# A change to a kernel

A Trainium2 kernel in raw Bass. Each change is traced through the code before it is run; then its result is given, and at the end why.

## The inputs

From the reference program:

~~~python
D_MODEL = 1024
BATCH = 1
SEQ = 256
DEPTH = 1
GRID_W = 64
N_MEM = 256
EPS = 1e-6
ATT_HEADS = 8
ATT_KV_HEADS = 2
ATT_HEAD_DIM = 64
ATT_WIDTH = ATT_HEADS * ATT_HEAD_DIM
KV_WIDTH = ATT_KV_HEADS * ATT_HEAD_DIM
ROPE_THETA = 10000.0
Q_BLOCK = 128
SGU_GROUPS = 4
SGU_WIDTH = 512
SGU_GROUP_CH = SGU_WIDTH // SGU_GROUPS
SGU_CHUNK = 128
IN_COLS = ATT_WIDTH + 2 * KV_WIDTH + 2 * SGU_WIDTH + 2 * D_MODEL
X_HEADS = 4
X_HEAD_DIM = 128
X_WIDTH = X_HEADS * X_HEAD_DIM
N_GROUPS = 4
EXPERTS_PER_GROUP = 4
N_EXPERTS = N_GROUPS * EXPERTS_PER_GROUP
TOP_K = 2
D_EXPERT = 512
DEPTH_2 = 2
N_MIXERS = 2
SB_HEADS = 16
SB_HEAD_DIM = D_MODEL // SB_HEADS
RET_HEADS = 8
RET_QK_DIM = D_MODEL // RET_HEADS
RET_V_DIM = 2 * RET_QK_DIM
RET_CHUNK = 128
ROPE_BASE = 10000.0
N_EXPERTS_2 = 16
EXPERTS_PER_GROUP_2 = N_EXPERTS_2 // N_GROUPS
D_EXPERT_2 = D_MODEL // 2
N_SB = (DEPTH_2 + 1) // 2
N_RET = DEPTH_2 // 2
DEEPNORM_ALPHA = (2 * DEPTH_2) ** 0.25
LN_EPS = 1e-5
def setup_inputs(seed=0):
    out = dict(first_inputs(seed))
    for name, value in second_inputs(seed + 1).items():
        if name != "x":
            out[name + "_2"] = value
    return out
def setup_inputs(seed=0):
    import zlib
    import numpy as np
    out = dict(_drawn_inputs(seed))
    spreads = {}
    factors = {'b_rg': 2.683, 'ret_gn_g_2': 8.0, 'router_b_2': 8.0}
    for name, (base, spread) in spreads.items():
        noise = np.random.default_rng([zlib.crc32(name.encode()), seed]).standard_normal(out[name].shape)
        drawn = base * np.exp(spread * noise) if base else spread * noise
        out[name] = __import__('jax').numpy.asarray(drawn.astype(out[name].dtype))
    for name, factor in factors.items():
        out[name] = (out[name] * factor).astype(out[name].dtype)
    return out
~~~

## The kernel

This version passes the check below. Parts that the changes do not touch are left out, as marked.

~~~python
from contextlib import ExitStack
import concourse.bass as bass
import numpy as np
from concourse import mybir
F32 = mybir.dt.float32
F32R = mybir.dt.float32r
I32 = mybir.dt.int32
U32 = mybir.dt.uint32
ALU = mybir.AluOpType
ACT = mybir.ActivationFunctionType
AX = mybir.AxisListType.X
P = 128
SEQ = 256
NT = SEQ // P
D = 1024
KC = D // P
# ... lines 17 to 23 stand in the diff
PER = 3
EPS_RMS = 1e-6
EPS_LN = 1e-5
ALPHA = 4.0 ** 0.25
ATT_SCALE = 64.0 ** -0.5
X_SCALE = 128.0 ** -0.5
BIG = 1e30
C_ID, C_NEGU, C_NEG1, C_CAUSAL, C_NEGMASK, C_PREFIX, C_ONES, C_SLOT = [i * P for i in range(8)]
# ... lines 32 to 34 left out
C_OFF = C_EXP + 16
C_PICK = C_OFF + 3
# ... lines 37 to 69 left out
def build(nc, A, out, stop, final_ready):
    ctx = ExitStack()
    def sb(name, shape, dt=F32):
        return ctx.enter_context(nc.sbuf_tensor(name, shape, dt))
    sems = {}
    def S(name):
        if name not in sems:
            sems[name] = ctx.enter_context(nc.semaphore(name))
        return sems[name]
    ring_lo = sb("ring_lo", [P, DRING, PAN])
    with nc.sbuf_tensor("ring_hi", [P, RING - DRING, PAN], F32) as ring_hi:
# ... lines 81 to 89 left out
    def slot(r):
        return ring_lo[:, r, :] if r < DRING else ring_hi[:, r - DRING, :]
    X = sb("X", [P, NT, D])
    with nc.sbuf_tensor("hT", [P, KC, SEQ], F32) as hT:
# ... lines 94 to 97 left out
    with nc.sbuf_tensor("Z", [P, 12288], F32) as Z:
        pass
    with nc.sbuf_tensor("Z_before_SELP", [P, 2560], F32):
        with nc.sbuf_tensor("SELP", [P, NT, 2 * P], F32R) as SELP:
            pass
    ROH, ROL = sb("ROH", [P, KC, SEQ], F32R), sb("ROL", [P, KC, SEQ], F32R)
    sb("Z_low", [P, ZR - 2 * KC * SEQ])
# ... lines 105 to 114 stand in the diff
    VT = sb("VT", [P, 2, 96])
    ADA = sb("ADA", [P, 96])
    GMOE = sb("GMOE", [P, KC])
    ADAB = sb("ADAB", [P, 2, 2, KC])
# ... lines 119 to 130 stand in the diff
    POS = sb("POS", [P, NT], I32)
    POSF = sb("POSF", [P, NT])
# ... lines 133 to 144 left out
    def cst(at, n=P, rows=slice(0, P)):
        return CST[rows, at:at + n]
# ... lines 147 to 154 left out
    def claim(pe, key, pool):
        b = POOLS[pool][turn[pool] % 4]
        turn[pool] += 1
        if uses[b]:
            pe.wait_ge(drained[b], uses[b])
        uses[b] += 1
        assert key not in where, key
        where[key] = (b, uses[b])
        return ps[:, b, :]
    def fill(ins, key):
        ins.then_inc(filled[where[key][0]], 1)
    def result(eng, key):
        b, k = where[key]
        eng.wait_ge(filled[b], k)
        return ps[:, b, :]
    def drain(ins, key):
        ins.then_inc(drained[where[key][0]], 1)
# ... lines 172 to 178 left out
    ada = [A["ada_w_2"][s // 2, s % 2] for s in range(4)]
    w_in, w_ckv, sbw, rtw = A["w_in"][0], A["w_ckv"][0], A["sb_w_in_2"][0], A["ret_w_in_2"][0]
    stream = [(("ckv", j), k8(w_ckv, 512 * j)) for j in range(2)]
    IN = [("q", 0, 512), ("kv", 512, 256), ("su", 768, 512), ("sv", 1280, 512), ("ga0", 1792, 512),
# ... lines 183 to 190 stand in the diff
    stream += [(("cq", 0), k8(A["w_cq"][0], 0)), (("co", 0), k4(A["w_co"][0], 0))]
    stream += [(("moe", 0), None)]
    stream += [(("sb", j), k8(sbw, 512 * j)) for j in range(6)]
    stream += [(("sb_out", j), k4(A["sb_w_out_2"][0], 512 * j)) for j in range(2)]
    stream += [(("moe", 1), None)]
    stream += [(("ret", j), k8(rtw, 512 * j)) for j in range(12)]
    stream += [(("ret_out", j), k4(A["ret_w_out_2"][0], 512 * j)) for j in range(4)]
    stream += [(("moe", 2), None)]
# ... lines 199 to 205 left out
    place, count, user, turn_d = {}, [0] * RING, [None] * RING, 0
    split_no = {}
    last_split = None
    for key, src in stream:
        for j in range(1 if src else PER * NE):
# ... lines 211 to 219 left out
            place[key, j] = (r, count[r], before)
            user[r] = (key, j)
        if src and key[0] not in DIRECT:
            split_no[key] = len(split_no)
            last_split = key
# ... lines 225 to 231 stand in the diff
        assert taken[progress[0]] == key, (taken[progress[0]], key)
        progress[0] += 1
        r, landed_at, _ = place[key, 0]
        pe.wait_ge(landed[r], landed_at)
        w = stream[order.index(key)][1][1]
        return slot(r)[:, 0:w].rearrange("p (c n) -> p c n", n=n)
# ... lines 238 to 248 left out
    MVV = DM[:, 1024:2048].rearrange("p (t n) -> p t n", t=NT)
# ... lines 250 to 255 left out
    GQT, GKT, GV = zv(10496, 4, SEQ), zv(11520, 2, SEQ), zv(12032, NT, P)
# ... lines 257 to 277 left out
    XEP = [x.rearrange("p (c s) -> p c s", s=P) for x in XEP]
# ... lines 279 to 285 stand in the diff
    SELT = RT[:, 64:96].rearrange("p (t e) -> p t e", t=NT)
    RKX = RT[:, 96:98]
    B_XG, B_TR, B_GU, B_Y = 4, 5, 6, 7
    def m(L, name):
        return S(f"m{L}_{name}")
# ... lines 291 to 294 left out
    def wait_pair(eng, L, name, v):
# ... lines 296 to 301 stand in the diff
            return nc.tensor.matmul(o, l, r, start=start, stop=stop, skip_group_check=True)
        def transposes(key, src, chunks):
            for j in range((chunks + 1) // 2):
                o = claim(pe, (key, j), "B")
# ... lines 306 to 328 left out
        def project(key, n=512):
# ... lines 330 to 355 left out
        def out_project(key, panels, at=0):
# ... lines 357 to 381 left out
        def ada_columns(n, o, row, ones):
            if to_moe(n):
                r = slice(64 * (n % 2), 64 * (n % 2) + 64)
                by8 = row.rearrange("p (i c) -> p c i", c=KC)
                for c in range(KC):
                    ins = mm(o[r, c:c + 1], by8[:, c, :], ones, True, True)
            else:
# ... lines 389 to 414 stand in the diff
                pe.wait_ge(drained[b], uses[b])
            for _ in range(n):
                mm(ps[:, b, :], ident, CST[:, 0:512], True, True)
        pe.wait_ge(S("cst_in"), 16)
        pe.wait_ge(S("vec_in"), 16 * 7)
        for i in range(2):
            o = claim(pe, ("vec", i), "B")
# ... lines 422 to 439 left out
        for nme, _, w in IN:
            project(("in", nme), w)
        def attention(tag, heads, q_at, k_at, v_at, half, fillers):
            def scores(h):
                o = claim(pe, (tag, "s", h), "B")
                for t in range(NT):
                    ins = mm(o[:, t * SEQ:(t + 1) * SEQ], q_at(h)[:, t * P:(t + 1) * P], k_at(h), t == 0, t == NT - 1)
                fill(ins, (tag, "s", h))
            def turn_probs(h):
                pe.wait_ge(S(f"{tag}_probs"), h + 1)
                o = claim(pe, (tag, "p", h), "B")
                pr = prob_buf[tag][h % 2]
                for c in range(2):
                    for t in range(NT):
                        ins = nc.tensor.transpose(o[:, c * SEQ + t * P:c * SEQ + (t + 1) * P],
                                                  pr[:, t, c * P:(c + 1) * P], ident)
                fill(ins, (tag, "p", h))
            def values(h):
                read(pe, (tag, "p", h))
                o = claim(pe, (tag, "v", h), "A")
                pt = probT_buf[tag][h % 2]
                rows = slice(64 * (h % 2), 64 * (h % 2) + 64) if half else slice(0, P)
                for c in range(2):
                    ins = mm(o[rows, 0:SEQ], v_at(h, c), pt[:, c * SEQ:(c + 1) * SEQ], c == 0, c == 1)
                fill(ins, (tag, "v", h))
            scores(0)
            for h in range(heads):
# ... lines 467 to 478 stand in the diff
        turned("gq", 4)
        turned("gk", 2)
        for t in range(NT):
            read(pe, (("in", "kv"), t))
# ... lines 483 to 489 stand in the diff
            o = claim(pe, ("sgu", t), "A")
            for g in range(4):
                ins = mm(o[:, g * P:(g + 1) * P], WST[:, g, :], SV[:, t, g * P:(g + 1) * P], True, True)
# ... lines 493 to 497 left out
            read(pe, ("g", "v", h))
# ... lines 499 to 509 stand in the diff
        turned("xc", KC)
        project_T(("cq", 0))
        for f in range(2):
            read(pe, (("cq", 0), f))
            read(pe, (("ckv", 0), f))
# ... lines 515 to 525 stand in the diff
                o = claim(pe, ("gate", s, h), "B")
                fill(mm(o, cst(C_ONES), GB[:, h * 512:(h + 1) * 512], True, True), ("gate", s, h))
        def moe(L):
# ... lines 529 to 542 left out
            acc = [claim(pe, ("y", L, i), "A") for i in range(4)]
# ... lines 544 to 549 left out
            mm(acc[3], YH[0][:, 0:P], YH[0], True, False).then_inc(m(L, "x_gu"), 1)
# ... lines 551 to 622 left out
            def expert(e, i, a, first, final):
# ... lines 624 to 631 left out
                for j in range(2):
                    pe.wait_ge(landed[s[j]], 16 * i + at[j])
# ... lines 634 to 655 left out
                pe.wait_ge(landed[s[2]], 16 * i + at[2])
# ... lines 657 to 691 left out
            expert(NE - 1, NE // 2 - 1, 1, False, True)
# ... lines 693 to 699 stand in the diff
            pe.wait_ge(S("x_ready"), 1)
            transposes("sbx", lambda t, c: X[:, t, c * P:(c + 1) * P], KC)
            keep_warm(4)
# ... lines 703 to 713 stand in the diff
            gate_rows(0)
            def logits(tag, j, stop):
                o = [claim(pe, (tag, 2 * j + k), "B") for k in range(2)]
                rows = [slice(64 * k, 64 * k + 64) for k in range(2)]
                for k in range(2):
                    mm(o[k][:, 0:256], SKT[rows[k], j, 0:P], SQT[rows[k], j, :], True, stop)
                for k in range(2):
# ... lines 721 to 728 stand in the diff
            def accumulate(h):
                pe.wait_ge(S("sp"), h + 1)
                o = ps[:, where[("z2", h)][0], :]
                e = SE[:, h, :]
                mm(o[:, 0:256], cst(C_NEGU), e[:, 0:256], False, False)
                mm(o[:, 256:384], cst(C_NEGU), e[:, 256:384], False, False)
                mm(o[:, 128:256], cst(C_NEG1), e[:, 256:384], False, False)
# ... lines 736 to 755 left out
            sb_values(7)
# ... lines 757 to 763 stand in the diff
            pe.wait_ge(S("x_ready"), 3)
            transposes("rx", lambda t, c: X[:, t, c * P:(c + 1) * P], KC)
            keep_warm(4)
# ... lines 767 to 782 stand in the diff
            for j in range(4, 8):
                for t in range(NT):
                    read(pe, (("ret", j), t))
            def ret_scores(h):
                o = claim(pe, ("rs", h), "B")
                mm(o[:, 0:256], RKT[:, h, 0:P], RQT[:, h, :], True, False)
                fill(mm(o[:, 256:384], RKT[:, h, P:SEQ], RQT[:, h, P:SEQ], False, True), ("rs", h))
            def ret_values(h):
                read(pe, ("rs", h))
                o = claim(pe, ("rv", h), "A")
# ... lines 793 to 797 left out
            for h in range(8):
                if h < 7:
                    ret_scores(h + 1)
                ret_values(h)
            for h in range(8):
                read(pe, ("rv", h))
            pe.wait_ge(S("ret_gated"), 1)
# ... lines 805 to 811 stand in the diff
            assert progress[0] == len(taken)
    @block.sync
    def _(sp):
        blocks_done = [None]
        def wait_expert_read(L, e, j):
            if j == 0:
                sp.wait_ge(S("table"), L + 1)
                blocks_done[0] = sp.value_load(TBL[0:1, L, 2, bass.ds(e, 1)], min_val=1, max_val=48)
            done = blocks_done[0]
            wait_expert(sp, L, "gu" if j < 2 else "y", e + 1)
            sp.wait_ge(m(L, "x_gu" if j < 2 else "xdone"), done)
        def wait_slot(key, j):
            before = place[key, j][2]
            if before is None:
                return
# ... lines 827 to 834 stand in the diff
                sp.wait_ge(*freed_by[old])
        def load(r, src, size):
            sp.dma_start(slot(r)[:, 0:size].rearrange("p (c n) -> p c n", n=src.shape[2]), src).then_inc(landed[r], 16)
# ... lines 838 to 840 left out
        sp.dma_start(MEM, A["mem"][0].rearrange("(t p) d -> p t d", p=P)).then_inc(S("mem_in"), 16)
        sp.dma_start(CST[:, :], A["cst"]).then_inc(S("cst_in"), 16)
# ... lines 843 to 848 left out
        def gains(i):
            sp.wait_ge(S("x_ready"), i + 1)
            for row, v in enumerate((A["ln_g_2"], A["ln_b_2"])):
                sp.dma_start(LNG[:, row, :], v[i // 2, i % 2].partition_broadcast(P)).then_inc(S("gains_in"), 16)
        for key, src in stream:
            if key == ("ckv", 1):
                sp.dma_start(X[:, :, :], A["x"][0].rearrange("(t p) d -> p t d", p=P)).then_inc(S("x_in"), 16)
            if src:
                if key in (("sb", 3), ("ret", 3)):
                    gains(0 if key[0] == "sb" else 2)
                if key == ("ret", 3):
                    sp.dma_start(DM[:, :], A["decay"]).then_inc(S("decay_in"), 16)
                if key == ("in", "ga0"):
                    sp.dma_start(LNG[:, 0, :], A["g_final"].partition_broadcast(P)).then_inc(S("gains_in"), 16)
                wait_slot(key, 0)
                load(place[key, 0][0], *src)
                for dst, row in small.get(key, ()):
                    sp.dma_start(dst, row).then_inc(S("small_in"), 16)
# ... lines 867 to 879 left out
        sp.wait_ge(S("x_ready"), final_ready)
        sp.dma_start(out.rearrange("o (t p) d -> p (o t) d", p=P), X[:, :, :]).then_inc(S("stored"), 16)
        sp.wait_ge(S("stored"), 16)
# ... lines 883 to 895 left out
    def _(act):
# ... lines 897 to 908 left out
        def turn_out(key, chunks, dest):
            scale, shift = TURN.get(key, (None, None))
            for j in range(0, (chunks + 1) // 2, 2):
# ... lines 912 to 920 left out
                drain(ins, (key, j))
        splits = [0]
        def split_next(key):
# ... lines 924 to 926 left out
            r, landed_at, _ = place[key, 0]
            act.wait_ge(landed[r], landed_at)
            size = stream[order.index(key)][1][1] // QUARTERS
            for q in range(QUARTERS):
# ... lines 931 to 934 left out
                nc.scalar.activation(WHI[:, q, 0:size], slot(r)[:, q * size:(q + 1) * size], Copy).then_inc(S("hi_split"), 1)
        def turn_split(key, chunks, at=0):
# ... lines 937 to 948 left out
        def move(key, dst, src=slice(0, 512), func=Copy, **k):
            o = result(act, key)
            drain(nc.scalar.activation(dst, o[:, src], func, **k), key)
# ... lines 952 to 960 left out
        nc.scalar.activation(MASK[:, 1, :], cst(C_NEGMASK), Copy).then_inc(S("mask_ready"), 1)
        nc.scalar.activation(SILC[:, :, :], bc(VT[:, 0, V_C:V_C + 8], [8, 32], 2), ACT.Silu).then_inc(S("silu_c"), 1)
# ... lines 963 to 975 left out
        for t in range(NT):
            o = result(act, (("in", "kv"), t))
            nc.scalar.activation(GV[:, t, :], o[:, 128:256], Copy)
            drain(nc.scalar.activation(QK5[:, t, 512:640], o[:, 0:128], Copy), (("in", "kv"), t))
        for nme, v, after in (("su", SU, "sv"), ("sv", SV, "ga0")):
            split_next(("in", after))
            for t in range(NT):
                move((("in", nme), t), v[:, t, :], func=ACT.Gelu_apprx_tanh)
        for nme, v, h, after in (("ga0", GA, 0, "ga1"), ("ga1", GA, 1, "gb0"), ("gb0", GBT, 0, "gb1"), ("gb1", GBT, 1, None)):
            if after:
                split_next(("in", after))
            for t in range(NT):
# ... lines 988 to 995 stand in the diff
                if h >= 2:
                    result(act, (tag, "p", h - 2))
                o = result(act, (tag, "s", h))
                for t in range(NT):
                    ins = nc.scalar.activation(prob_buf[tag][h % 2][:, t, :], o[:, t * SEQ:(t + 1) * SEQ], ACT.Exp,
                                               bias=SX[:, h % 2, 0, t:t + 1], scale=scale, accum_out=SX[:, h % 2, 1, t:t + 1])
                drain(ins, (tag, "s", h))
            exps(0)
            for h in range(heads):
                if h + 1 < heads:
                    exps(h + 1)
                if h < len(fillers):
                    ada_copy(fillers[h])
# ... lines 1009 to 1033 stand in the diff
                act.wait_ge(S("xn_ready"), 4)
            else:
                act.wait_ge(S("x_ready"), 2 * L)
            for t in range(NT):
                nc.scalar.activation(XHR[t].rearrange("p (c i) -> p c i", c=KC), src[:, t, :].rearrange("p (i c) -> p c i", c=KC),
# ... lines 1039 to 1110 left out
            expert(NE - 2, NE // 2 - 1, 0, False)
            expert(NE - 1, NE // 2 - 1, 1, True)
# ... lines 1113 to 1119 stand in the diff
            for j in range(4):
                split_next(("sb", j + 1))
                for f in range(2):
                    q = 4 * (j % 2) + 2 * f
                    move((("sb", j), f), halves((SQT if j < 2 else SKT)[:, q:q + 2, :]), scale=(ATT_SCALE if j < 2 else 1.0))
# ... lines 1125 to 1140 left out
            def values_high(h):
                o = result(act, ("sv", h))
                r = slice(64 * (h % 2), 64 * (h % 2) + 64)
                nc.scalar.activation(HTH[r, h // 2, :], o[r, 0:SEQ], Copy).then_inc(S("sv_high"), 1)
            for h in range(16):
                act.wait_ge(S("logit"), h + 1)
                move(("z2", h), SE[:, h, :], slice(0, 384), ACT.Exp)
# ... lines 1148 to 1150 left out
            for h in range(12, 16):
# ... lines 1152 to 1161 stand in the diff
            for j in range(4):
                split_next(("ret", j + 1))
                for t in range(NT):
                    move((("ret", j), t), (RQRAW if j < 2 else RKRAW)[:, t, 512 * (j % 2):512 * (j % 2) + 512])
            act.wait_ge(S("ret_roped"), 1)
            for j in range(4, 6):
# ... lines 1168 to 1173 stand in the diff
                split_next(("ret", j + 1))
                for t in range(NT):
                    move((("ret", j), t), RV[:, t, 512 * (j - 4):512 * (j - 3)])
            for j in range(8, 12):
                if j < 11:
                    split_next(("ret", j + 1))
                for t in range(NT):
                    move((("ret", j), t), RG[:, t, 512 * (j - 8):512 * (j - 7)], func=ACT.Silu)
            gate_out(2)
            split_next(("ret_out", 0))
# ... lines 1184 to 1189 stand in the diff
    @block.vector
    def _(dve):
        V = nc.vector
        chain = [0]
        def link(ins):
            chain[0] += 1
            ins.then_inc(S("dve"), 1)
            dve.wait_ge(S("dve"), chain[0])
# ... lines 1198 to 1225 left out
        def turn_out(key, chunks, dest):
            scale, shift = TURN.get(key, (None, None))
            for j in range(1, (chunks + 1) // 2, 2):
# ... lines 1229 to 1237 left out
                drain(ins, (key, j))
        turned_banks = [0]
        def turn_split(key, chunks, at=0):
            scale, shift = TURN.get(key, (None, None))
            for j in range((chunks + 1) // 2):
# ... lines 1243 to 1245 left out
                if shift:
# ... lines 1247 to 1250 left out
                    drain(V.tensor_tensor(HTL[:, both, :], hT[:, both, :], HTH[:, both, :].bitcast(F32), ALU.subtract), (key, j))
# ... lines 1252 to 1259 left out
                drain(ins, (key, j))
        def split_values(key, rows, c):
            o = result(dve, key)
            link(V.tensor_copy(HTH[rows, c, :], o[rows, 0:SEQ]))
            drain(V.tensor_tensor(HTL[rows, c, :], o[rows, 0:SEQ], HTH[rows, c, :].bitcast(F32), ALU.subtract), key)
        dve.wait_ge(S("mem_in"), 16)
        rms_to(MEMN, MEM, S("xn_ready"))
        for i, r in enumerate((52, 96)):
            o = result(dve, ("vec", i))
            drain(V.tensor_copy(VT[:, i, 0:r], o[:, 0:r]), ("vec", i))
# ... lines 1270 to 1275 left out
        drain(V.tensor_copy(WST[:, :, :].rearrange("p g q -> p (g q)"), o), ("ws", 0))
# ... lines 1277 to 1285 left out
        link(V.scalar_tensor_tensor(out=RR, in0=KK, scalar=-6.28125, in1=bc(ANG, [2, 128], 1), op0=ALU.mult, op1=ALU.add))
        link(V.scalar_tensor_tensor(out=RR, in0=KK, scalar=-(2 * np.pi - 6.28125), in1=RR, op0=ALU.mult, op1=ALU.add))
        link(V.tensor_scalar(RR[:, 0, :], RR[:, 0, :], np.pi / 2, None, ALU.add))
        V.tensor_scalar(RR, RR, 3.1415925, -3.1415925, ALU.min, ALU.max).then_inc(S("angles"), 1)
        def ada_sum(n):
            o = result(dve, ("adac", n))
            if to_moe(n):
                r, m = slice(64 * (n % 2), 64 * (n % 2) + 64), n % 6 // 2
                at = 24 * (n // 6) + 8 * m
# ... lines 1295 to 1316 stand in the diff
            read(dve, (("in", "kv"), t))
# ... lines 1318 to 1352 left out
        def attention(tag, heads, scale, fillers, out_rows):
            def maxima(h):
                o = result(dve, (tag, "s", h))
                link(V.tensor_reduce(SX[:, h % 2, 0, :], o.rearrange("p (t k) -> p t k", t=NT), AX, ALU.max))
                V.tensor_scalar(SX[:, h % 2, 0, :], SX[:, h % 2, 0, :], -scale, None, ALU.mult).then_inc(S(f"{tag}_max"), 1)
            def normalise(h):
                read(dve, (tag, "s", h))
                link(V.reciprocal(SX[:, h % 2, 2, :], SX[:, h % 2, 1, :]))
                for t in range(NT):
                    pr = prob_buf[tag][h % 2][:, t, :]
                    ins = V.tensor_scalar(pr, pr, SX[:, h % 2, 2, t:t + 1], None, ALU.mult)
                ins.then_inc(S(f"{tag}_probs"), 1)
            def values_out(h):
                split_values((tag, "v", h), *out_rows(h))
            maxima(0)
            for h in range(heads):
                if h + 1 < heads:
                    maxima(h + 1)
                normalise(h)
                if 1 <= h <= len(fillers):
                    ada_sum(fillers[h - 1])
                if h >= 1:
                    values_out(h - 1)
            values_out(heads - 1)
            if len(fillers) >= heads:
# ... lines 1378 to 1384 stand in the diff
            for g in range(4):
                v = SU[:, t, g * P:(g + 1) * P]
                ins = V.scalar_tensor_tensor(out=v, in0=o[:, g * P:(g + 1) * P], scalar=VT[:, 0, V_BS + g:V_BS + g + 1], in1=v, op0=ALU.add, op1=ALU.mult)
            drain(ins, ("sgu", t))
        turn_split("sg", 4, 4)
        for t in range(NT):
            for h in range(2):
                read(dve, (("in", f"ga{h}"), t))
                v = GA[:, t, 512 * h:512 * h + 512]
                drain(V.tensor_tensor(v, result(dve, ("att_out", "o", t, h)), v, ALU.mult), ("att_out", "o", t, h))
        for t in range(NT):
            for h in range(2):
                read(dve, (("in", f"gb{h}"), t))
                v, g = GBT[:, t, 512 * h:512 * h + 512], GA[:, t, 512 * h:512 * h + 512]
                drain(V.tensor_tensor(v, result(dve, ("sgu_out", "o", t, h)), v, ALU.mult), ("sgu_out", "o", t, h))
# ... lines 1400 to 1405 stand in the diff
                for h in range(2):
                    v = X[:, t, 512 * h:512 * h + 512]
                    drain(V.tensor_tensor(v, result(dve, keys(t, h)), v, ALU.add), keys(t, h))
            for t in range(NT):
                for h in range(2):
# ... lines 1411 to 1418 stand in the diff
            em = RT[:, 192:224].rearrange("p (t e) -> p t e", t=NT)
            link(V.tensor_tensor(oh, bc(cst(C_GRP, 16), [NT, 16], 1), gidx.broadcast_to([P, NT, 16]), ALU.is_equal))
# ... lines 1421 to 1427 left out
        def diag(s):
            dve.wait_ge(S("ada_set"), s + 1)
            V.tensor_tensor(GB[:, :].rearrange("p (c n) -> p c n", n=P), bc(ident, [KC, P], 1),
                            ADA[:, 24 * s + 16:24 * s + 24].unsqueeze(2).broadcast_to([P, KC, P]), ALU.mult).then_inc(S("diag"), 1)
# ... lines 1432 to 1437 stand in the diff
            turn_out(("moe", L), KC, lambda c: hT[:, c, :])
# ... lines 1439 to 1441 left out
            o = result(dve, ("route", L))[:, 0:64].rearrange("p (t e) -> p t e", t=NT)[:, :, 0:nr]
            lg = RT[:, 256:256 + 2 * nr].rearrange("p (t e) -> p t e", t=NT)
            drain(V.tensor_tensor(lg, o, bc((BR1 if L == 0 else BR2)[:, :], [NT, nr], 1), ALU.add), ("route", L))
# ... lines 1445 to 1500 left out
            drain(V.tensor_scalar(RANK, RANK, -1.0, None, ALU.add), ("rank", L))
# ... lines 1502 to 1594 left out
        def deepnorm(keys, s, k):
            for h in range(2):
                read(dve, ("gate", s, h))
            for t in range(NT):
                for h in range(2):
                    o = result(dve, keys(t, h))
                    tmp = SM[:, :, :].rearrange("p a b -> p (a b)")[:, 0:512]
                    drain(V.tensor_tensor(tmp, o, GB[:, 512 * h:512 * h + 512], ALU.mult), keys(t, h))
# ... lines 1603 to 1616 left out
        if NLAYER > 0:
            moe(0)
            residual(lambda t, h: ("y", 0, 2 * t + h))
            rstd(moments(lambda t: X[:, t, :], D, EPS_RMS, True))
# ... lines 1621 to 1623 left out
                ins = V.scalar_tensor_tensor(out=v, in0=v, scalar=RS[:, 0, t:t + 1], in1=LNG[:, 0, :], op0=ALU.mult, op1=ALU.mult)
# ... lines 1625 to 1631 stand in the diff
                o = result(dve, ("z2", h))
# ... lines 1633 to 1635 left out
                V.tensor_tensor(d, d, bc(cst(C_CAUSAL), [2, P], 1), ALU.mult).then_inc(S("sp"), 1)
            def values_out(h):
                dve.wait_ge(S("sv_high"), h + 1)
# ... lines 1639 to 1650 stand in the diff
                    values_out(h - 5)
# ... lines 1652 to 1654 left out
            deepnorm(lambda t, h: ("sb_out", "o", t, h), 0, 1)
        if NLAYER > 1:
# ... lines 1657 to 1664 stand in the diff
                    for t in range(NT):
                        read(dve, (("ret", 2 * n + j), t))
                x = raw.rearrange("p t (h d) -> p t h d", d=P)
                y = dst.rearrange("p t (h d) -> p t h d", d=P)
                for t in range(NT):
# ... lines 1670 to 1679 left out
                    if n == 1 and t == 1:
# ... lines 1681 to 1697 stand in the diff
                if h >= 2:
                    result(dve, ("rv", h - 2))
                o = result(dve, ("rs", h))
                drain(V.tensor_tensor(SM[:, h % 2, :], o[:, 0:384], DM[:, 384 * h:384 * h + 384], ALU.mult), ("rs", h))
            def stats(h):
                o = result(dve, ("rv", h))
                return moments(lambda t: o[:, 256 * t:256 * t + 256], 256, EPS_LN, False, h % 2)
            def gated(h, k):
# ... lines 1706 to 1713 left out
                drain(ins, ("rv", h))
# ... lines 1715 to 1722 left out
            for h in range(8):
                if h < 7:
                    decayed(h + 1)
                k_[h] = stats(h)
                if h >= 1:
                    gated(h - 1, k_[h - 1])
            gated(7, k_[7])
            turn_split("ro", 16)
            deepnorm(lambda t, h: ("ret_out", "o", t, h), 2, 3)
        if NLAYER > 2:
            moe(2)
# ... lines 1734 to 1737 left out
    def _(pool):
# ... lines 1739 to 1762 left out
        def rows_low(L):
# ... lines 1764 to 1766 left out
            for t in range(NT):
                pool.wait_ge(S("rows_high"), NT * L + t + 1)
                nc.gpsimd.tensor_tensor(XLR[t].rearrange("p (c i) -> p c i", c=KC), src[:, t, :].rearrange("p (i c) -> p c i", c=KC),
                                        XHR[t].bitcast(F32).rearrange("p (c i) -> p c i", c=KC), ALU.subtract).then_inc(S("rows_low"), 1)
# ... lines 1771 to 1801 left out
def kernel(**inputs):
# ... lines 1803 to 1805 left out
    arrays, A = {}, {}
    given = [(name, np.ascontiguousarray(inputs[name])) for name in NAMES] + [("cst", constants()), ("decay", decay_table())]
    for name, a in given:
        arrays[f"in_{name}"] = a
        A[name] = nc.dram_tensor(f"in_{name}", a.shape, mybir.dt.from_np(a.dtype), kind="ExternalInput").ap()
# ... lines 1811 to 1814 left out
~~~

## The check

Each version is built for the chip and then run in the instruction-level simulator with its race detector on. The run must end, and the outputs must be finite and agree with the reference within bounds. A version can fail by a data race, a semaphore race, a deadlock, NaN or inf, wrong values, a read of memory that it has not written, or a refusal by the build. The simulator fills memory that was never written with NaN and refuses most reads of bytes that still belong to an earlier tile.

## Change 1, to the kernel above

~~~diff
--- before.py
+++ after.py
@@ -17,7 +17,6 @@
 PAN = 4096
 RING = 6
 DRING = 3
-ADA_PE = 12
 QUARTERS = 4
 CAP = 64
 NE = 16
@@ -105,10 +104,14 @@
     SELTS = sb("SELTS", [P, 3, SEQ], F32R)
     YHS = sb("YHS", [P, 3, 512], F32R)
     sb("Z_high", [P, 12288 - ZT])
-    with nc.sbuf_tensor("XSPLIT", [P, 2 * NT, D], F32R) as XSPLIT:
+    with nc.sbuf_tensor("XSPLIT", [P, 3, D], F32R) as XSPLIT:
         pass
     DM = sb("DM", [P, 3072])
     AROW = sb("AROW", [P, 2, 512])
+    with nc.sbuf_tensor("XSPLIT_last", [P, D], F32R) as XSPLIT_last:
+        pass
+    WST = sb("WST", [P, 4, P])
+    GQK = sb("GQK", [P, 10, 64])
     LNG = sb("LNG", [P, 2, D])
     GB = sb("GB", [P, D])
     CST = sb("CST", [P, CST_COLS])
@@ -119,12 +122,10 @@
     MASK = sb("MASK", [P, 2, P], F32R)
     UNREAD = sb("UNREAD", [P, 1])
     SILC = sb("SILC", [P, KC, 32])
-    WST = sb("WST", [P, 4, P])
     WR1 = sb("WR1", [P, KC, 20])
     WR2 = sb("WR2", [P, KC, 16])
     BR1 = sb("BR1", [P, 20])
     BR2 = sb("BR2", [P, 16])
-    GQK = sb("GQK", [P, 10, 64])
     SGB = GB[:, :].rearrange("p (k n) -> p k n", k=2)
     SM = sb("SM", [P, 2, 384])
     CS2 = sb("CS2", [P, 2, NT, 64])
@@ -183,8 +184,8 @@
           ("ga1", 2304, 512), ("gb0", 2816, 512), ("gb1", 3328, 512)]
     def ada_panels(ns):
         return [(("ada", n), k8(ada[n // 6], 512 * (n % 6))) for n in ns]
-    ADA_AFTER = {("in", "gb1"): range(8), ("cq", 0): range(8, 12), ("sb", 1): (12,), ("sb", 2): (13,), ("sb", 3): (14,), ("sb", 4): (15,), ("sb", 5): (16, 17),
-                 ("ret", 1): (18,), ("ret", 2): (19,), ("ret", 6): (20,), ("ret", 7): (21,), ("ret", 8): (22,), ("ret", 9): (23,)}
+    ADA_AFTER = {("in", "gb1"): (0, 1), ("sgu_out", 0): (2, 3), ("w_out", 1): (4, 5), ("cq", 0): (6,), ("co", 0): (7, 8), ("moe", 0): (9, 10),
+                 ("sb", 5): (11, 12, 13), ("sb_out", 1): (14, 15), ("moe", 1): (16, 17, 18, 19), ("ret", 5): (20, 21), ("ret_out", 3): (22, 23)}
     stream += [(("in", n), k8(w_in, c0, w)) for n, c0, w in IN]
     stream += [(("att_out", 0), k4(A["w_att_out"][0], 0)), (("sgu_out", 0), k4(A["w_sgu_out"][0], 0))]
     stream += [(("w_out", j), k4(A["w_out"][0], 512 * j)) for j in range(2)]
@@ -225,7 +226,7 @@
     split_keys = list(split_no)
     order = [key for key, _ in stream]
     progress = [0]
-    taken = [key for key in order if key[0] != "ada" or key[1] < ADA_PE]
+    taken = order
     freed_by, op_reads = {}, [0]
     landed = [S(f"landed{r}") for r in range(RING)]
     def panel(pe, key, n):
@@ -279,7 +280,7 @@
     XEX = RT[:, 512:1024].rearrange("p (c s) -> p c s", s=CAP)
     SELX = mb(0, 256, 256).rearrange("p (t s) -> p t s", t=NT)
     ROWS = [XROWS[:, :], SM[:, :, :].rearrange("p a b -> p (a b)")[:, 256:768]]
-    XHR, XLR = [XSPLIT[:, t, :] for t in range(NT)], [XSPLIT[:, NT + t, :] for t in range(NT)]
+    XHR, XLR = [XSPLIT[:, 0, :], XSPLIT[:, 1, :]], [XSPLIT[:, 2, :], XSPLIT_last[:, :]]
     YH, YL = [YHS[:, a, :] for a in range(3)], [YLS[:, a, :] for a in range(3)]
     RANK = RT[:, 0:32].rearrange("p (t e) -> p t e", t=NT)
     COMB = RT[:, 32:64].rearrange("p (t e) -> p t e", t=NT)
@@ -296,6 +297,7 @@
         eng.wait_ge(S("pair_" + name), v + L * (NE // 2 if name == "sel" else NE))
     block = ctx.enter_context(nc.Block())
     NLAYER = sum(1 for k in order if k[0] == "moe")
+    MOE_ADA = [(9, 10), (16, 17, 18, 19)]
     @block.tensor
     def _(pe):
         def mm(o, l, r, start, stop):
@@ -389,26 +391,27 @@
                 for f in range(4):
                     ins = mm(o[:, f:f + 1], row[:, f * P:(f + 1) * P], ones, True, True)
             fill(ins, ("adac", n))
-        def ada_flush():
+        def ada_flush(pool="B"):
             if pending:
                 n = pending.pop()
                 read(pe, ("ada", n))
-                ada_columns(n, claim(pe, ("adac", n), "A"), AROW[:, 0, :], cst(C_PICK, 1))
-        def ada_panel(n):
-            ada_flush()
+                ada_columns(n, claim(pe, ("adac", n), pool), AROW[:, n % 2, :], cst(C_PICK, 1))
+        def ada_panel(n, pool="B"):
+            ada_flush(pool)
             w = panel(pe, ("ada", n), 512)
             if n == 0:
                 pe.wait_ge(S("silu_c"), 1)
-            o = claim(pe, ("ada", n), "A")
+            o = claim(pe, ("ada", n), pool)
             for c in range(KC):
                 g = 32 * (c % 4)
                 ins = mm(o[g:g + 32, :], SILC[:, c, :], w[:, c, :], c < 4, c >= 4)
             fill(ins, ("ada", n))
             released(("ada", n), ("ada", n))
             pending.append(n)
-        def ada_turn(n):
-            pe.wait_ge(S("ada_acc"), n + 1 - ADA_PE)
-            ada_columns(n, claim(pe, ("adac", n), "B"), AROW[:, n % 2, :], cst(C_ONES, 1))
+        def ada_panels_now(*ns):
+            for n in ns:
+                ada_panel(n)
+            ada_flush()
         def keep_warm(n):
             b = POOLS["B"][turn["B"] % 4]
             if uses[b]:
@@ -467,12 +470,13 @@
                 if h + 1 < heads:
                     scores(h + 1)
                 if h < len(fillers):
-                    ada_panel(fillers[h])
+                    ada_panel(fillers[h], "A")
+                elif h == len(fillers):
+                    ada_flush("A")
                 turn_probs(h)
                 if h >= 1:
                     values(h - 1)
             values(heads - 1)
-            ada_flush()
         pe.wait_ge(S("qk_roped"), 1)
         transposes("gq", lambda t, c: QR[:, t, c * P:(c + 1) * P], 4)
         transposes("gk", lambda t, c: KD[:, t, c * P:(c + 1) * P], 2)
@@ -483,7 +487,7 @@
         def half_rows(h):
             return slice(64 * (h % 2), 64 * (h % 2) + 64)
         attention("g", 8, lambda h: GQT[half_rows(h), h // 2, :], lambda h: GKT[half_rows(h), h // 4, :],
-                  lambda h, c: GV[:, c, 64 * (h // 4):64 * (h // 4) + 64], True, list(range(8)))
+                  lambda h, c: GV[:, c, 64 * (h // 4):64 * (h // 4) + 64], True, [0, 1])
         read(pe, ("ws", 0))
         for t in range(NT):
             pe.wait_ge(S("sv_normed"), t + 1)
@@ -499,11 +503,13 @@
         out_project("att_out", 1)
         turned("sg", 4)
         out_project("sgu_out", 1, 4)
+        ada_panels_now(2, 3)
         pe.wait_ge(S("merged"), 4)
         transposes("mg", lambda t, c: GA[:, t, c * P:(c + 1) * P], KC)
         turned("mg", KC)
         out_project("w_out", 2)
-        keep_warm(7)
+        ada_panels_now(4, 5)
+        keep_warm(2)
         pe.wait_ge(S("xn_ready"), 3)
         transposes("xc", lambda t, c: XN[:, t, c * P:(c + 1) * P], KC)
         keep_warm(2)
@@ -515,11 +521,12 @@
         for t in range(NT):
             read(pe, (("ckv", 1), t))
         attention("c", 4, lambda h: CQT[:, h, :], lambda h: MKT[:, h, :],
-                  lambda h, c: MVV[:, c, h * P:(h + 1) * P], False, list(range(8, 12)))
+                  lambda h, c: MVV[:, c, h * P:(h + 1) * P], False, [6])
         for h in range(4):
             read(pe, ("c", "v", h))
         out_project("co", 1)
-        keep_warm(6)
+        ada_panels_now(7, 8)
+        keep_warm(2)
         def gate_rows(s):
             pe.wait_ge(S("diag"), s + 1)
             for h in range(2):
@@ -693,7 +700,9 @@
             wait_expert(pe, L, "ye", NE)
             wait_expert(pe, L, "swt", NE)
             scatter(1, True)
-            keep_warm(8 if L == 0 else 16 if L == 1 else 0)
+            if L < 2:
+                ada_panels_now(*MOE_ADA[L])
+                keep_warm((2, 8)[L])
         if NLAYER > 0:
             moe(0)
         if ("sb", 0) in order:
@@ -703,11 +712,8 @@
             turned("sbx", KC)
             for j in range(4):
                 project_T(("sb", j))
-                if j >= 2:
-                    ada_turn(10 + j)
             for j in range(4, 6):
                 project(("sb", j))
-                ada_turn(10 + j)
             for j in range(4):
                 for f in range(2):
                     read(pe, (("sb", j), f))
@@ -721,8 +727,9 @@
                     fill(mm(o[k][:, 256:384], SKT[rows[k], j, P:SEQ], SQT[rows[k], j, P:SEQ], False, stop), (tag, 2 * j + k))
             for j in range(8):
                 logits("z1", j, True)
-                if j in (3, 5):
-                    ada_turn(15 + j // 2)
+                if j in (1, 3, 5):
+                    ada_panel(11 + j // 2, "A")
+            ada_flush("A")
             for j in range(4, 6):
                 for t in range(NT):
                     read(pe, (("sb", j), t))
@@ -757,7 +764,8 @@
             for h in range(16):
                 read(pe, ("sv", h))
             out_project("sb_out", 2)
-            keep_warm(16)
+            ada_panels_now(14, 15)
+            keep_warm(10)
         if NLAYER > 1:
             moe(1)
         if ("ret", 0) in order:
@@ -767,16 +775,12 @@
             turned("rx", KC)
             for j in range(6):
                 project(("ret", j))
-                if j in (1, 3):
-                    ada_turn(18 + j // 2)
+            ada_panels_now(20, 21)
             pe.wait_ge(S("ret_roped"), 1)
             transposes("rq", lambda t, c: RQ[:, t, c * P:(c + 1) * P], KC)
             transposes("rk", lambda t, c: RK[:, t, c * P:(c + 1) * P], KC)
-            ada_turn(20)
             for j in range(6, 12):
                 project(("ret", j))
-                if 7 <= j <= 9:
-                    ada_turn(14 + j)
             turned("rq", KC)
             turned("rk", KC)
             gate_rows(2)
@@ -805,7 +809,8 @@
             transposes("ro", lambda t, c: RG[:, t, c * P:(c + 1) * P], 16)
             turned("ro", 16)
             out_project("ret_out", 4)
-            keep_warm(14)
+            ada_panels_now(22, 23)
+            keep_warm(8)
         if NLAYER > 2:
             moe(2)
         if stop is None:
@@ -827,8 +832,6 @@
             old, k = before
             if old[0] == "moe":
                 wait_expert_read(old[1], k // PER, k % PER)
-            elif old[0] == "ada" and old[1] >= ADA_PE:
-                sp.wait_ge(S("ada_acc"), old[1] + 1 - ADA_PE)
             elif old in split_no and place[key, j][0] < DRING:
                 sp.wait_ge(S("lo_split"), QUARTERS * (split_no[old] + 1))
             else:
@@ -988,8 +991,9 @@
                 move((("in", nme), t), v[:, t, 512 * h:512 * h + 512], func=ACT.Sigmoid)
         turn_out("gq", 4, lambda c: GQT[:, c, :])
         turn_out("gk", 2, lambda c: GKT[:, c, :])
-        def ada_copy(n):
-            move(("ada", n), AROW[:, 0, :])
+        def ada_copy(*ns):
+            for n in ns:
+                move(("ada", n), AROW[:, n % 2, :])
         def attention(tag, heads, scale, fillers):
             def exps(h):
                 act.wait_ge(S(f"{tag}_max"), h + 1)
@@ -1009,25 +1013,28 @@
                 if h >= 2:
                     result(act, (tag, "v", h - 2))
                 move((tag, "p", h), probT_buf[tag][h % 2])
-        attention("g", 8, ATT_SCALE, list(range(8)))
+        attention("g", 8, ATT_SCALE, [0, 1])
         split_next(("att_out", 0))
         turn_split("sg", 4, 4)
         split_next(("sgu_out", 0))
+        ada_copy(2, 3)
         split_next(("w_out", 0))
         turn_split("mg", KC)
         split_next(("w_out", 1))
+        ada_copy(4, 5)
         split_next(("cq", 0))
         turn_split("xc", KC)
         for f in range(2):
             move((("cq", 0), f), halves(CQT[:, 2 * f:2 * f + 2, :]))
-        attention("c", 4, X_SCALE, list(range(8, 12)))
+        attention("c", 4, X_SCALE, [6])
         split_next(("co", 0))
+        ada_copy(7, 8)
         def gate_out(s):
             for h in range(2):
                 move(("gate", s, h), GB[:, h * 512:(h + 1) * 512])
         def moe(L):
             if L > 0:
-                act.wait_ge(S("ada_set"), 2 * L)
+                act.wait_ge(S("ada_scale"), 2 * L)
             turn_out(("moe", L), KC, lambda c: hT[:, c, :])
             src = XN if L == 0 else X
             if L == 0:
@@ -1113,7 +1120,8 @@
         if NLAYER > 0:
             moe(0)
         if ("sb", 0) in order:
-            act.wait_ge(S("ada_set"), 1)
+            ada_copy(9, 10)
+            act.wait_ge(S("ada_scale"), 1)
             result(act, ("y", 0, 3))
             split_next(("sb", 0))
             turn_split("sbx", KC)
@@ -1152,10 +1160,12 @@
                 values_high(h)
             split_next(("sb_out", 0))
             split_next(("sb_out", 1))
+            ada_copy(14, 15)
         if NLAYER > 1:
             moe(1)
         if ("ret", 0) in order:
-            act.wait_ge(S("ada_set"), 3)
+            ada_copy(16, 17, 18, 19)
+            act.wait_ge(S("ada_scale"), 3)
             result(act, ("y", 1, 3))
             split_next(("ret", 0))
             turn_split("rx", KC)
@@ -1168,6 +1178,7 @@
                 split_next(("ret", j + 1))
                 for t in range(NT):
                     move((("ret", j), t), RV[:, t, 512 * (j - 4):512 * (j - 3)])
+            ada_copy(20, 21)
             turn_out("rq", KC, lambda c: RQT[:, c, :])
             turn_out("rk", KC, lambda c: RKT[:, c, :])
             for j in range(6, 8):
@@ -1184,6 +1195,7 @@
             turn_split("ro", 16)
             for j in range(1, 4):
                 split_next(("ret_out", j))
+            ada_copy(22, 23)
         if NLAYER > 2:
             moe(2)
     norms = []
@@ -1295,22 +1307,10 @@
                 drain(V.tensor_tensor(ADA[r, at:at + 8], o[r, 0:8], ADAB[r, n // 12, m, :], ALU.add), ("adac", n))
             else:
                 drain(V.tensor_tensor(ADA[:, 4 * n:4 * n + 4], o[:, 0:4], VT[:, 1, 4 * n:4 * n + 4], ALU.add), ("adac", n))
-            if n % 6 == 5:
+            if n % 6 == 3 or n % 6 == 5:
                 read(dve, ("adac", n))
-                v = ADA[:, 4 * n - 12:4 * n + 4]
-                V.tensor_scalar(v, v, 1.0, None, ALU.add).then_inc(S("ada_set"), 1)
-        def ada_dot(n):
-            r, landed_at, _ = place[("ada", n), 0]
-            dve.wait_ge(landed[r], landed_at)
-            if n >= ADA_PE + 2:
-                result(dve, ("adac", n - 2))
-            w = slot(r).rearrange("p (c n) -> p c n", n=512)
-            acc = AROW[:, n % 2, :]
-            ins = V.tensor_scalar(acc, w[:, 0, :], SILC[:, 0, 0:1], None, ALU.mult)
-            for c in range(1, KC):
-                link(ins)
-                ins = V.scalar_tensor_tensor(out=acc, in0=w[:, c, :], scalar=SILC[:, c, 0:1], in1=acc, op0=ALU.mult, op1=ALU.add)
-            ins.then_inc(S("ada_acc"), 1)
+                v = ADA[:, 4 * n - 4:4 * n + 4]
+                V.tensor_scalar(v, v, 1.0, None, ALU.add).then_inc(S("ada_scale" if n % 6 == 3 else "ada_set"), 1)
         dve.wait_ge(S("small_in"), 16 * 13)
         for t in range(NT):
             read(dve, (("in", "q"), t))
@@ -1378,7 +1378,7 @@
                 ada_sum(fillers[heads - 1])
         def half_rows(h):
             return slice(64 * (h % 2), 64 * (h % 2) + 64)
-        attention("g", 8, ATT_SCALE, list(range(8)), lambda h: (half_rows(h), h // 2))
+        attention("g", 8, ATT_SCALE, [0, 1], lambda h: (half_rows(h), h // 2))
         for t in range(NT):
             read(dve, (("in", "su"), t))
             o = result(dve, ("sgu", t))
@@ -1400,6 +1400,8 @@
                 read(dve, ("sgu_out", "o", t, h))
                 read(dve, ("att_out", "o", t, h))
                 V.tensor_tensor(g, g, v, ALU.add).then_inc(S("merged"), 1)
+        ada_sum(2)
+        ada_sum(3)
         turn_split("mg", KC)
         def residual(keys):
             for t in range(NT):
@@ -1411,8 +1413,10 @@
                     read(dve, keys(t, h))
         residual(lambda t, h: ("w_out", "o", t, h))
         rms_to(XN, X, S("xn_ready"))
+        ada_sum(4)
+        ada_sum(5)
         turn_split("xc", KC)
-        attention("c", 4, X_SCALE, list(range(8, 12)), lambda h: (slice(0, P), h))
+        attention("c", 4, X_SCALE, [6], lambda h: (slice(0, P), h))
         residual(lambda t, h: ("co", "o", t, h))
         def top_two(L, logits, gidx):
             oh = RT[:, 160:192].rearrange("p (t e) -> p t e", t=NT)
@@ -1432,6 +1436,10 @@
         def moe(L):
             if L == 0:
                 rms_to(XN, X, S("xn_ready"))
+            for n in ((7, 8), (14, 15), (22, 23))[L]:
+                ada_sum(n)
+            if L:
+                dve.wait_ge(S("ada_scale"), 2 * L)
             V.memset(YH[0].bitcast(F32), 0.0).then_inc(S("acc_zero"), 1)
             pad = RT[:, 304:320].rearrange("p (t e) -> p t e", t=NT)
             V.memset(pad, -BIG)
@@ -1625,7 +1633,10 @@
             ins.then_inc(S("x_ready"), 1)
             dve.wait_ge(S("x_ready"), 1)
         if ("sb", 0) in order:
+            ada_sum(9)
+            ada_sum(10)
             diag(0)
+            dve.wait_ge(S("ada_scale"), 1)
             turn_split("sbx", KC)
             def weights(h):
                 dve.wait_ge(S("log1p"), h // 4 + 1)
@@ -1639,12 +1650,11 @@
                 o = result(dve, ("sv", h))
                 r = half_rows(h)
                 drain(V.tensor_tensor(HTL[r, h // 2, :], o[r, 0:SEQ], HTH[r, h // 2, :].bitcast(F32), ALU.subtract), ("sv", h))
-            dve.wait_ge(S("silu_c"), 1)
-            ada_dot(12)
-            for n in range(13, 18):
-                ada_dot(n)
-                ada_sum(n - 1)
-            ada_sum(17)
+            for n in (11, 12, 13):
+                o = result(dve, ("ada", n))
+                drain(V.tensor_copy(AROW[:, n % 2, :], o), ("ada", n))
+            for n in (11, 12, 13):
+                ada_sum(n)
             for h in range(16):
                 weights(h)
                 if h % 2 and h >= 5:
@@ -1657,8 +1667,10 @@
             moe(1)
             deepnorm(lambda t, h: ("y", 1, 2 * t + h), 1, 2)
         if ("ret", 0) in order:
+            for n in range(16, 20):
+                ada_sum(n)
+            dve.wait_ge(S("ada_scale"), 3)
             turn_split("rx", KC)
-            ada_dot(18)
             dve.wait_ge(S("cos_sin"), 1)
             for n, (raw, dst) in enumerate(((RQRAW, RQ), (RKRAW, RK))):
                 for j in range(2):
@@ -1681,17 +1693,10 @@
                         ins.then_inc(S("ret_roped"), 1)
                     else:
                         link(ins)
-                if n == 0:
-                    ada_dot(19)
-                    ada_sum(18)
-            ada_dot(20)
-            ada_sum(19)
+            ada_sum(20)
+            ada_sum(21)
             turn_out("rq", KC, lambda c: RQT[:, c, :])
             turn_out("rk", KC, lambda c: RKT[:, c, :])
-            for n in range(21, 24):
-                ada_dot(n)
-                ada_sum(n - 1)
-            ada_sum(23)
             diag(2)
             dve.wait_ge(S("decay_in"), 16)
             def decayed(h):
~~~

### Trace

1. Hunks in order.
   - `ADA_PE` goes.
   - `XSPLIT` shrinks to 3 rows over `DM`. `XSPLIT_last` is laid under `WST` and `GQK`, which move up.
   - `ADA_AFTER` moves the 24 panels. `taken = order`.
   - `XLR[1]` becomes `XSPLIT_last`. `MOE_ADA` is new.
   - PE: `ada_flush`/`ada_panel` take a pool, `AROW[:, n % 2, :]` is used, `ada_turn` goes, and `ada_panels_now` is added at seven places plus pool A panels in the `z1` logits.
   - SP: the `ada_acc` wait goes.
   - ACT: `ada_copy(*ns)`, and waits on `ada_scale`.
   - DVE: `ada_sum` splits its +1, `ada_dot` goes, and sums and copies are placed anew.

2. Bytes. `XSPLIT` is 3·1024·4 = 12288, exactly `DM` (3072·4). `AROW` (4096) is no longer under it. `XSPLIT_last` is 4096; `WST` 2048 + `GQK` 2560 = 4608 covers it, so `LNG` is untouched. The total is unchanged because both tensors only move.

3. Does `XLR[1]` overwrite live `WST` or `GQK`? The PE reads `WST` in `("sgu", t)`, which DVE awaits with `result(dve, ("sgu", t))`. `GQK` loads through the small DMAs awaited by `small_in`. The pool writes `XLR[1]` only after `rows_high`, which ACT raises after `xn_ready` 4, which comes after all that DVE work. No later printed line uses either tensor. The order is transitive.

4. Stream against PE calls, since `assert taken[progress[0]] == key` refuses a mismatch. Stream: in.., 0,1, att_out, sgu_out, 2,3, w_out×2, 4,5, cq, 6, co, 7,8, moe0, 9,10, sb0-5, 11-13, sb_out×2, 14,15, moe1, 16-19, ret0-5, 20,21, ret6-11, ret_out×4, 22,23, moe2. In the PE block the `z1` loop gives 11+0, 11+1, 11+2 at j = 1, 3, 5, and every other call sits in the same place. It matches.

5. Slots. The SP now falls to the final `else` for old ada panels, and `released(("ada", n), ("ada", n))` runs for every n. The placement lines are left out. Can ACT wait for a panel that lies behind an unread ada panel? The tightest is j = 5 in ret: `split_next(("ret", 6))` precedes `ada_copy(20, 21)`. If dense panels rotate over three low slots, ret 6 follows ret 5, ada 20, ada 21 and reuses ret 5's slot, already split. It does not need ada 20 consumed.

6. Attention g: h=0 issues ada 0; h=1 flushes 0 and issues 1; h=2 equals `len(fillers)` and flushes 1. ACT copies at h=0 and 1; DVE sums 0 at h=1 and 1 at h=2. Pool A claims run ada0, adac0, ada1, v0, adac1 (on ada0's bank, drained by ACT), v1 (on adac0's bank, drained by the sum at h=1). `scores(h + 1)` stands before the flush, so `maxima` is not held. In attention c, 6 is issued at h=0, flushed at h=1, summed at h=1. Both close.

7. `ada_panels_now(2, 3)`: B claims ada2, adac2, ada3, adac3. `transposes("mg")` then takes four B banks, the second needing `ada_sum(2)`. DVE runs it after the `merged` increments, and those need nothing of ada 2. The pairs 4,5 and 7,8 have the same shape: DVE finishes `rms_to` first, then sums, then turns.

8. The long one, `ada_panels_now(16..19)`: ada16, adac16, ada17, adac17, ada18, then adac18 reuses adac16's bank and waits for `ada_sum(16)`. DVE reaches that after `deepnorm(("y",1,..))`, whose `y` banks were filled by the final scatter and whose gate rows come from hidden moe lines. `gains(2)` on SP sits at ret 3, later than anything this deepnorm needs. ACT copies 16 and 17 without DVE. No cycle in what is printed.

9. The sb phase: could DVE's order of copies 11, 12, 13 and only then sums lock? Pool A claims: ada11, adac11, ada12, adac12, ada13 (ada11's bank, drained by copy), adac13 (adac11's bank, needing sum 11). Sum 11 needs copy 13, which needs the ada13 fill, already issued. Sum 13 needs the PE past logits j = 7. DVE's first `weights` also needs `z2`, issued after every `z1`, so `z1` cannot depend on `weights`. It holds.

10. `AROW` halves: copy 13 writes half 1 that adac11 read. `result(dve, ("ada", 13))` stands after it, and matmuls complete in program order per the Trainium skill's TensorE page ("strict FIFO"). DVE's copy 12 and ACT's copy 14 on half 0 are chained through adac12 and the ada14 fill. Copy 9 to copy 11 is likewise chained.

11. Operands: `V.tensor_copy(AROW, o)` is a VectorE read of PSUM, fp32 to SBUF, legal in the skill's PSUM page. `C_PICK` takes one row from each 32-row group, right for columns that hold four partial sums; the old `C_ONES` belonged to the removed `ada_dot`.

12. Values. At n=3, `ADA[:, 8:16]` gets +1; at n=5, `16:24`; n=9 gives `32:40`, which is 24+8 with both row halves summed (8 then 9). Together these equal the old `8:24`. `ada_scale` rises at 3, 9, 15, 21. Waits: sb ≥ 1, moe1 ≥ 2, ret ≥ 3, moe2 ≥ 4, each covering its shift and scale panels. `ada_set` rises at 5, 11, 17, 23; `diag(0)` needs 1, `diag(2)` needs 3, and 17 is summed at the start of ret.

13. DVE's turns now read `ADA` behind their own `ada_scale` waits in `moe(L)`, sb and ret. Inside `ada_sum`, `read(dve, ("adac", n))` precedes the +1. The removed DVE `silu_c` wait guarded only `ada_dot`; the PE keeps its own at n == 0.

14. Banks after moe: ada 9 and 10 take B banks straight after the scatter. The PE has waited on `ye` and `swt` for all experts, and gather and gate-up results must be evacuated before y exists. The rotation entering moe 1 changes (8 new B claims against 6). How `route` and `rank` meet the fixed banks 4 to 7 is left out. Before moe 0 twelve claims are added, a multiple of four.

15. Nothing printed fails. The riskiest new access is the early use of pool B after the last scatter, closed as far as visible by `wait_expert(pe, L, "ye", NE)` and `"swt"`. Next is `XLR[1]` over `WST`, closed by `rows_high` behind `xn_ready`. The remaining doubt lies in the hidden placement and moe lines. The forecast is a pass.

Verdict before the run: it passes the check (chance of passing: 81 in 100).

### Result

The version passed the check. It also gave the right result on a Trainium2 chip.

## Why change 1 passed

A near version deadlocked:

~~~text
DeadlockException: Deadlock detected!
simulate(): machine quiescent with 66 timeline(s) still parked — deadlock:
  core 0 I-11663: parked on SemWait { wait: SyncWait { sync_type: semaphore, id: 103, ant_name: Some("filled3"), wait_mode: sem_ge_imm, wait_value: Some(34), wait_reg: None }, receive_overhead_ns: 7 }
  core 0 I-12768: parked on SemWait { wait: SyncWait { sync_type: semaphore, id: 233, ant_name: Some("square"), wait_mode: sem_ge_imm, wait_value: Some(17), wait_reg: None }, receive_overhead_ns: 35 }
[cut]
~~~

From that version to this one (the hunks that bear on the fault; 6 others are left out):

~~~diff
--- before.py
+++ after.py
@@ -776,5 +776,5 @@
             for j in range(6):
                 project(("ret", j))
-            ada_panels_now(18, 19)
+            ada_panels_now(20, 21)
             pe.wait_ge(S("ret_roped"), 1)
             transposes("rq", lambda t, c: RQ[:, t, c * P:(c + 1) * P], KC)
@@ -804,8 +804,4 @@
                     ret_scores(h + 1)
                 ret_values(h)
-                if h in (2, 4):
-                    ada_panel(19 + h // 2)
-                elif h == 6:
-                    ada_flush()
             for h in range(8):
                 read(pe, ("rv", h))
@@ -1699,6 +1694,6 @@
                     else:
                         link(ins)
-            ada_sum(18)
-            ada_sum(19)
+            ada_sum(20)
+            ada_sum(21)
             turn_out("rq", KC, lambda c: RQT[:, c, :])
             turn_out("rk", KC, lambda c: RKT[:, c, :])
@@ -1738,6 +1733,4 @@
                     gated(h - 1, k_[h - 1])
             gated(7, k_[7])
-            ada_sum(20)
-            ada_sum(21)
             turn_split("ro", 16)
             deepnorm(lambda t, h: ("ret_out", "o", t, h), 2, 3)
~~~

In both versions each pool claim waits for the last drain of its bank, so a claim that reuses an `adac` bank is safe only if DVE reaches the matching `ada_sum` without needing PE work issued after that claim.

The near version issued panels 20 and 21 inside the retention loop, from pool B. From h = 4 its B claims run rs5, adac20, ada21, rs6, rs7, adac21. With four banks, adac21 falls on adac20's bank, and `claim` waits on `drained` for `ada_sum(20)`. That sum stood after `gated(7, k_[7])`, whose `stats(7)` needs `("rv", 7)`. The PE issues `ret_values(7)` only after the h = 6 flush, so the cycle closes. The message's wait on `filled3` for 34 may be a wait for `("rv", 7)`; the message names neither engine nor key. The role of the `square` wait is not shown.

Here `ada_panels_now(20, 21)` precedes the `rq` transposes and takes exactly four B banks. The second `rq` transpose claim may wait for `ada_sum(20)`, but DVE reaches it after roping `ret` 0 to 3, all projected earlier. The sums stand before `turn_out("rq", ...)`, so nothing they need lies behind the PE's wait. The rule comes from the code: `if uses[b]: pe.wait_ge(drained[b], uses[b])`.

The trace in hindsight. The forecast was right, but no step walks the banks of panels 20 and 21, where the near version failed; step 5 treats only their slots. The method of steps 8 and 9, finding who drains an `adac` bank before its reuse, is the right one, and both counts recompute. Step 5 rests on the left-out placement lines, steps 8 and 14 on hidden moe lines, and step 11's reading of `C_PICK` on constants not printed. The pass settles for this build the doubts on slots, on the rotation into the moe layers and on early pool B use after the scatter.

To carry over. When matmul work that claims rotating PSUM banks is placed inside a loop, count the claims until its bank comes round again, and check that the engine draining it gets there without needing anything the PE issues after that claim.
